# A change to a kernel

A Trainium2 kernel in raw Bass. Each change is traced through the code before it is run; then its result is given, and at the end why.

## The inputs

From the reference program:

~~~python
D_MODEL = 1024
BATCH = 1
SEQ = 512
DEPTH = 2
CHUNK = 64
MEM_LEN = 256
EPS = 1e-6
NEG_INF = -1e30
A_Q_HEADS = 8
A_KV_HEADS = 2
A_HEAD_DIM = 64
A_WINDOW = 128
A_WIN_CHUNKS = A_WINDOW // CHUNK
A_WIDTH = A_Q_HEADS * A_HEAD_DIM
B_HEADS = 4
B_KEY_DIM = 128
B_VAL_DIM = 128
B_WIDTH = B_HEADS * B_VAL_DIM
ROT_BASE = 10000.0
C_WIDTH = D_MODEL
C_CONV = 3
X_HEADS = 4
X_HEAD_DIM = D_MODEL // X_HEADS
EVEN_SPLITS = (A_WIDTH,
               A_KV_HEADS * A_HEAD_DIM,
               A_KV_HEADS * A_HEAD_DIM,
               A_WIDTH,
               B_HEADS * B_KEY_DIM,
               B_HEADS * B_KEY_DIM,
               B_WIDTH,
               B_WIDTH)
EVEN_IN = sum(EVEN_SPLITS)
EVEN_SPLIT_POINTS = tuple(int(p) for p in np.cumsum(EVEN_SPLITS)[:-1])
MIX_WIDTH = A_WIDTH + B_WIDTH
ODD_IN = 4 * C_WIDTH
N_EVEN = (DEPTH + 1) // 2
N_ODD = DEPTH // 2
DEPTH_2 = 1
POOL_WINDOWS = (2, 4, 8, 16)
POOL_GROUPS = 4
POOL_GROUP_DIM = D_MODEL // 8
MLA_HEADS = 8
def setup_inputs(seed=0):
    out = dict(first_inputs(seed))
    for name, value in second_inputs(seed + 1).items():
        if name != "x":
            out[name + "_2"] = value
    return out
def setup_inputs(seed=0):
    import zlib
    import numpy as np
    out = dict(_drawn_inputs(seed))
    spreads = {}
    factors = {'e_norm': 3.01,
     'e_sink': 64.0,
     'o_norm': 2.917,
     'o_conv_b': 3.846,
     'c_norm': 8.0,
     'c_mem_norm': 8.0,
     'gate_b_2': 6.28,
     'q_norm_g_2': 5.214,
     'kv_norm_g_2': 5.827,
     'mem_norm_g_2': 8.0,
     'b_router_group_2': 64.0,
     'b_router_expert_2': 31.384,
     'pool_scale_2': 8.0,
     'ffn_norm_g_2': 4.813}
    for name, (base, spread) in spreads.items():
        noise = np.random.default_rng([zlib.crc32(name.encode()), seed]).standard_normal(out[name].shape)
        drawn = base * np.exp(spread * noise) if base else spread * noise
        out[name] = __import__('jax').numpy.asarray(drawn.astype(out[name].dtype))
    for name, factor in factors.items():
        out[name] = (out[name] * factor).astype(out[name].dtype)
    return out
~~~

## The kernel

This version passes the check below. Parts that the changes do not touch are left out, as marked.

~~~python
from contextlib import ExitStack
import numpy as np
import concourse.bass as bass
from concourse import mybir
F32 = mybir.dt.float32
F32R = mybir.dt.float32r
I32 = mybir.dt.int32
ALU = mybir.AluOpType
ACT = mybir.ActivationFunctionType
AX = mybir.AxisListType
P = 128
T = 512
TT = T // P
D = 1024
KT = D // P
# ... lines 16 to 21 left out
BANKS = 4
# ... lines 23 to 26 left out
QUADS = EXPERTS // 4
# ... lines 28 to 55 left out
UNIT0, ACC0, RELEASE = {}, {}, []
_u = _a = _used = 0
for _name, _n, _accs, _ends in STREAM:
    UNIT0[_name], ACC0[_name] = _u, _a
# ... lines 60 to 88 left out
def build(nc, stream, x_in, mem_in, mem2_in, vectors, tables, decay, window, causal, pool_edge, positions, ident_in,
          router_w, router_b, iota_in, slot_in, before_in, w_gu, w_dn, out):
    ctx = ExitStack()
    with ctx:
# ... lines 93 to 96 left out
        X = sb("X", [P, KT, T])
        xa_hi = sb("xa_hi", [P, KT, T], F32R)
        xa_lo = sb("xa_lo", [P, KT, T], F32R)
# ... lines 100 to 102 left out
        arena = sb("arena", [P, 11264])
# ... lines 104 to 113 left out
        rck = sb("rck", [P, 4])
        nsink = sb("nsink", [P, KT])
        rcf = sb("rcf", [P, 4])
        rcq = sb("rcq", [P, 4])
# ... lines 118 to 136 left out
        ex_low = sb("ex_low", [P, KT * T])
        ex_raw = sb("ex_raw", [P, TT, D])
        def ps(name, shape):
            return ctx.enter_context(nc.psum_tensor(name, shape, F32))
        G = ps("G", [P, BANKS, T])
        S = ps("S", [P, 2, T])
        TR = ps("TR", [P, T])
        O = ps("O", [P, T])
        def V(name, j):
            return vec[:, VECTORS[name][0] + j:VECTORS[name][0] + j + 1]
# ... lines 147 to 154 left out
        lat_hi = cm_hi[:, :].rearrange("p (a b) -> p a b", a=5)
        lat_lo = cm_lo[:, :].rearrange("p (a b) -> p a b", a=5)
# ... lines 157 to 160 left out
        full = sem("acc_full")
        evac = sem("acc_evacuated")
# ... lines 163 to 166 left out
        col_full = sem("norm_cols")
        col_root = sem("norm_root")
        diag = sem("norm_diag")
        bc_full = sem("norm_bc")
# ... lines 171 to 183 left out
        dve_order = sem("dve_order")
# ... lines 185 to 244 left out
        NORMS = [("e", KT, T, KT), ("m0", KT, MEM, KT), ("c0", KT, T, KT), ("o", KT, T, KT), ("m1", KT, MEM, KT),
                 ("c1", KT, T, KT), ("fm", 2 * KT, T, KT), ("kvd", 2, T, 2), ("qd", 3, T, 3),
# ... lines 247 to 264 left out
        SU = {}
        n = 0
        for name, k in (("swa", 16), ("x0", 8), ("x1", 8), ("mla", 32), ("x2", 8)):
            SU[name] = n
# ... lines 269 to 271 left out
        for name, k in (("ag", 4), ("bg", 4), ("conv", 8), ("mla", 8), ("pool", 8), ("mem", 8)):
# ... lines 273 to 289 left out
        c_gl, c_gs, c_y32 = A(3072, 2, T), A(4096, 2, T), A(5120, 2, T)
        RBq, RBk = A(0, T), A(512, T)
        krope = A(1024, 2, T)
        cos2, sin2 = A(2048, T), A(2560, T)
        cosq, sinq = A(3072, T), A(3584, T)
        rope_pos, rope_cos, rope_sin, rope_ang, rope_turns = A(9216, T), A(9216, T), A(9728, T), A(10240, T), A(10752, T)
        maskc = A(4096, P)
        RBf = A(4224, T)
        sumsq_f, diag_f = U[:, 7, :], U[:, 6, :]
        qrope = A(4992, 2, T)
# ... lines 300 to 305 stand in the diff
        p_y32 = A(1664, 2, T)
        pooled = [A(1664, T), A(2176, T), A(7168, T), A(10624, T)]
        m2raw, q2 = A(2816, KT, MEM), A(3072, 4, T)
        k2t, v2t = A(5120, 4, MEM), A(6144, 2, T)
        P2, PT2 = A(0, 2, T), A(1024, 4, T)
        rw = A(0, KT, 36)
        r_b, r_iota = A(288, 36), A(324, 32)
        r_lg = A(356, 4, 36)
        r_t = [A(512 + 128 * i, 4, 32) for i in range(8)]
        r_s = [A(1536 + 4 * i, 4) for i in range(16)]
        r_iota64 = A(1600, 32)
        gu_w = [[A(4096, KT, 512), ex_low[:, :].rearrange("p (k n) -> p k n", k=KT)],
# ... lines 318 to 323 left out
        before = A(10624, P)
# ... lines 325 to 327 left out
        tok_hi = xa_hi[:, :, :].rearrange("p (t a) c -> p t (a c)", t=TT)
        tok_lo = xa_lo[:, :, :].rearrange("p (t a) c -> p t (a c)", t=TT)
        sel = yb_hi[:, 0:4, :].rearrange("p a b -> p (a b)")[:, 0:TT * 2 * P].rearrange("p (t s) -> p t s", t=TT)
        wsel = U[:, 6:8, :].rearrange("p a b -> p (a b)").rearrange("p (t s) -> p t s", t=TT)
        sel_t = [yb_hi[:, 4 + i, :] for i in range(2)]
        ys_hi = mem_hi.rearrange("p a b -> p (a b)").rearrange("p (a b) -> p a b", b=T)
        ys_lo = mem_lo.rearrange("p a b -> p (a b)").rearrange("p (a b) -> p a b", b=T)
        xg = U[:, 0:4, :].rearrange("p a (b c) -> p (a b) c", c=2 * P)
        hid = [U[:, 4, i * FFN:(i + 1) * FFN] for i in range(2)]
        hid_t = [U[:, 5, i * 2 * P:(i + 1) * 2 * P] for i in range(2)]
        silu_g = [RB[:, 0:2 * P], RB[:, 2 * P:4 * P]]
        pair_bank = (O, TR)
# ... lines 340 to 346 stand in the diff
        def ret_o(h):
            return O[:, :] if h % 2 == 0 else TR[:, :]
        def ret_sums(h):
            return G[:, 2 if h < 3 else 1, :]
        def x_o(j):
# ... lines 352 to 357 stand in the diff
            sp.dma_start(vec[:, :], vectors).then_inc(vec_land, 16)
            sp.dma_start(w_ring[:, 0, :], stream[0]).then_inc(landed[0], 16)
            for f in range(KT):
                sp.dma_start(X[:, f, :], x_in[:, f, :]).then_inc(x_land[f], 16)
            sp.dma_start(ident[:, :], ident_in).then_inc(boot, 16)
            sp.dma_start(cosT, tables[0]).then_inc(boot, 16)
            sp.dma_start(sinT, tables[1]).then_inc(boot, 16)
            sp.dma_start(RBm[:, :], window).then_inc(boot, 16)
            for n in range(1, RING):
                sp.dma_start(w_ring[:, n, :], stream[IN_DRAM[n]]).then_inc(landed[n], 16)
# ... lines 368 to 380 left out
            sp.wait_ge(full, ACC0["w_out"] + KT)
# ... lines 382 to 413 left out
        def _(pool):
            nc.gpsimd.memset(ones[:, :], 1.0).then_inc(consts, 1)
            nc.gpsimd.memset(eps[:, :], EPS).then_inc(consts, 1)
            def lows(first, last):
                with pool.Fori(first // RING, last // RING) as r:
# ... lines 419 to 424 left out
        def _(act):
            act.wait_ge(consts, 2)
            state = {"high": 0}
            def highs_through(n):
                while state["high"] <= min(n, LOADED_PADDED - 1):
                    m = state["high"]
                    act.wait_ge(landed[m % RING], 16 * (m // RING + 1))
                    if m >= RING:
                        kind, value = RELEASE[m - RING]
                        act.wait_ge(full if kind == "full" else used, value)
                    nc.scalar.activation(hi_ring[:, m % RING, :], w_ring[:, m % RING, :], ACT.Copy).then_inc(high, 1)
                    state["high"] += 1
            def unit_done(name, i):
                highs_through(UNIT0[name] + i + RING)
# ... lines 439 to 448 left out
            def norm_root(name, width):
                i, _, _, n, w, _ = NB[name]
                act.wait_ge(col_full, i + 1)
                nc.scalar.activation(root[:, 0:w // P], O[:, 0:w // P], ACT.Sqrt, bias=eps[:, :],
                                     scale=1.0 / width).then_inc(col_root, 1)
# ... lines 454 to 474 left out
            def gate(acc, g, logits, result, func, bias=0.0):
                act.wait_ge(evac, acc + 1)
# ... lines 477 to 527 left out
            def mem_norm(name, raw, landed_sem, gain, beside):
                for f in range(KT):
                    norm_tile(name, f, raw[:, f, :], V(gain, f), mem_hi[:, f, :], (landed_sem, 16))
# ... lines 531 to 535 left out
            def residual(stage, norm, gain, split=True):
                for f in range(KT):
                    unit_done(stage, f)
                    norm_tile(norm, f, X[:, f, :], V(gain, f) if gain else None, xa_hi[:, f, :],
                              (evac, ACC0[stage] + f + 1))
            mem_norm("m0", Umem, mem_land[0], "m_norm0", "e_out")
            residual("e_out", "c0", "c_norm0")
            def cross(i, norm):
                for name, k in ((f"k{i}", 8), (f"v{i}a", 4), (f"v{i}b", 4), (f"q{i}", 8)):
                    for j in range(k):
                        unit_done(name, j)
                        if name[0] == "k" and j == 2:
                            norm_root(norm, D)
                base = SU[f"x{i}"]
# ... lines 550 to 553 left out
                for u in range(8):
                    hp, t = divmod(u, TT)
# ... lines 556 to 562 left out
            OB = {"x0": 8, "x1": 16, "mla": 24, "x2": 32}
# ... lines 564 to 567 left out
            norm_root("o", D)
            for f in range(KT):
                for i in range(4):
                    unit_done("conv", 4 * f + i)
# ... lines 572 to 577 left out
            for i, (dst, arg) in enumerate(((cos2, rope_cos), (sin2, rope_sin))):
# ... lines 579 to 581 left out
            for f in range(KT):
                unit_done("o1", f)
                act.wait_ge(evac, ACC0["o1"] + f + 1)
                nc.scalar.activation(xa_hi[:, f, :], X[:, f, :], ACT.Identity,
# ... lines 586 to 589 left out
                nc.scalar.activation(sq[:, 0, :], X[:, f, :], ACT.Square).then_inc(xsq, 1)
                act.wait_ge(ssq, tile0 + 2 * f)
                nc.scalar.activation(sq[:, 1, :], X[:, f, :], ACT.Square, scale=V("final1", f)).then_inc(xsq, 1)
            unit_done("kvd", 0)
            act.wait_ge(col_full, i + 1)
            nc.scalar.activation(root[:, :], O[:, 0:4], ACT.Sqrt, bias=eps[:, :], scale=1.0 / D).then_inc(fm_root, 1)
            act.wait_ge(fm_mid, 1)
            nc.scalar.activation(root[:, :], fm_ss[:, :], ACT.Sqrt, bias=eps[:, :], scale=1.0 / D).then_inc(col_root, 1)
            unit_done("kvd", 1)
            for j in range(2):
                norm_tile("kvd", j, U[:, 3 + j, :], V("kv_norm", j), lat_hi[:, 3 + j, :],
                          (evac, ACC0["kvd"] + j + 1))
            unit_done("kr", 0)
            norm_root("kvd", 256)
            for j in range(3):
# ... lines 605 to 631 stand in the diff
                    norm_root("m2", D)
                unit_done("br_mla", 2 * f)
                gate(ACC0["br_mla"] + 2 * f, GB["mla"] + f, b_gl, b_gs, ACT.Sigmoid, V("gate_b1", f))
                if 2 <= f < 6:
                    for g in (2 * f - 4, 2 * f - 3):
                        norm_tile("m2", g, m2raw[:, g, :], V("m2_norm", g), mem_hi[:, g, :], (mem_land[2], 16))
                unit_done("br_mla", 2 * f + 1)
            for g in range(4):
                high_of((y_ready, YB["pooled"] + g + 1), pooled[g], yb_hi[:, g, :])
            for g in range(4):
                unit_done("k2", g)
            for j in range(4):
                unit_done("v2", j)
            unit_done("pool_w", 0)
            for g in range(4):
                high_of((evac, ACC0["pool_w"] + g + 1), p_y32[:, g % 2, :], yb_hi[:, 4 + g, :])
            def merged_high(f):
                high_of((y_ready, YB["merged"] + f + 1), U[:, f, :], xa_hi[:, f, :])
            def branch(stage, g0, bias, last=False):
                for f in range(0, KT, 2):
                    for e in range(2):
                        unit_done(stage, f // 2 * 3 + e)
                        gate(ACC0[stage] + 2 * f + e, g0 + f + e, b_gl, b_gs, ACT.Sigmoid, V(bias, f + e))
                    if last and f == KT - 2:
                        act.wait_ge(full, ACC0[stage] + 2 * f + 2)
                        for h in range(f):
                            merged_high(h)
                    unit_done(stage, f // 2 * 3 + 2)
            branch("g_pool", GB["pool"], "gate_b0")
            for j in range(4):
                unit_done("xq", j)
            base = SU["x2"]
# ... lines 664 to 667 left out
            for u in range(8):
                hp, t = divmod(u, TT)
# ... lines 670 to 672 left out
                if u == 6:
                    unit_done("g_mem", 0)
                if t == TT - 1:
                    for e in range(2):
                        j = 2 * hp + e
                        high_of((o_full, OB["x2"] + j + 1), x2_o(j), yb_hi[:, j, :])
# ... lines 679 to 686 left out
            def raw_rows(f):
                act.wait_ge(tr_full, f + 1)
                src = (O[:, :], TR[:, :])[f % 2].rearrange("p (t n) -> p t n", t=TT)
                nc.scalar.activation(ex_raw[:, :, f * P:(f + 1) * P], src, ACT.Copy).then_inc(raw_up, 1)
            for f in range(KT):
                unit_done("w_out", f)
                norm_tile("ffn", f, X[:, f, :], None, None, (evac, ACC0["w_out"] + f + 1))
                if f:
                    raw_rows(f - 1)
            norm_root("ffn", D)
# ... lines 697 to 699 left out
            for t in range(TT):
                nc.scalar.activation(tok_hi[:, t, :], ex_raw[:, t, :], ACT.Copy, scale=rc[:, t:t + 1]).then_inc(tm_hi, 1)
# ... lines 702 to 732 left out
            def round_of(rd):
                first = rd * QUADS
# ... lines 735 to 738 left out
            def squares(again, added):
                base = NB["f2"][1] + again * KT
                for f in range(KT):
# ... lines 742 to 748 left out
                    nc.scalar.activation(sq[:, f % 2, :], X[:, f, :], ACT.Square).then_inc(xsq, 1)
# ... lines 750 to 758 left out
            for f in range(KT):
                nc.scalar.activation(U[:, f, :], X[:, f, :], ACT.Identity, scale=V("final2", f)).then_inc(gained, 1)
        @block.vector
        def _(dve):
# ... lines 763 to 765 left out
            def note(ins):
                ins.then_inc(dve_order, 1)
                state["n"] += 1
            def settle():
                dve.wait_ge(dve_order, state["n"])
            def do(ins):
                note(ins)
                settle()
# ... lines 774 to 787 left out
            def norm_cols(name, dst):
                i, _, _, n, w, _ = NB[name]
                dve.wait_ge(col_root, i + 1)
                do(nc.vector.reciprocal(dst[:, 0:w // P], root[:, 0:w // P]))
                for t in range(w // P):
                    ins = nc.vector.tensor_scalar(sq[:, 0, t * P:(t + 1) * P], ident[:, :], dst[:, t:t + 1], None,
                                                  ALU.mult)
                    if t < w // P - 1:
                        note(ins)
                ins.then_inc(diag, 1)
            def norm_bc(name, dst):
                i, w = BC[name], NB[name][4]
                dve.wait_ge(bc_full, i + 1)
                nc.vector.tensor_copy(dst[:, 0:w], TR[:, 0:w]).then_inc(rb_ready, 1)
                dve.wait_ge(rb_ready, i + 1)
# ... lines 803 to 805 left out
            def take(a):
                dve.wait_ge(full, a + 1)
            def scaled(a, dst, by, w=T, done=1):
                take(a)
                nc.vector.tensor_tensor(dst, G[:, a % BANKS, 0:w], by, ALU.mult).then_inc(evac, done)
            def by_token(a, dst, col):
                take(a)
                nc.vector.tensor_scalar(dst, G[:, a % BANKS, 0:T], col, None, ALU.mult).then_inc(evac, 1)
            def rotate_pair(a, heads, cos, sin):
# ... lines 815 to 818 left out
                nc.vector.tensor_tensor(rot4[:, 3, :], pB, cos, ALU.mult).then_inc(evac, 1)
                settle()
                dve.wait_ge(evac, a + 1)
# ... lines 822 to 827 left out
                ins.then_inc(evac, 1)
                settle()
                dve.wait_ge(evac, a + 2)
            def rotated(a, cos, sin):
                take(a)
                bank = G[:, a % BANKS, :]
# ... lines 834 to 839 left out
                ins.then_inc(evac, 1)
                settle()
                dve.wait_ge(evac, a + 1)
            def maxima(u, heads, width, scale, mask=None, mask_at=0):
# ... lines 844 to 847 left out
                else:
# ... lines 849 to 852 left out
                    part = score(u, mask_at, width)
# ... lines 854 to 857 left out
            def negative_maxima(u, width, scale, mask, sink):
                dve.wait_ge(s_full, u + 1)
                for h in range(2):
                    part = score(u, h * width, (h + 1) * width)
# ... lines 862 to 866 left out
            def normalise(u, heads, width, probs, sink=False):
                dve.wait_ge(s_exp, u + 1)
                if sink:
                    do(nc.vector.tensor_tensor(den[:, at(u), 0:heads], den[:, at(u), 0:heads],
                                               esnk[:, at(u), 0:heads], ALU.add))
                do(nc.vector.reciprocal(rcp[:, at(u), 0:heads], den[:, at(u), 0:heads]))
                for h in range(heads):
                    part = prob(probs, u, h * width, (h + 1) * width)
                    ins = nc.vector.tensor_scalar(part, part, rcp[:, at(u), h:h + 1], None, ALU.mult)
                    if h < heads - 1:
                        note(ins)
                ins.then_inc(s_norm, 1)
# ... lines 879 to 900 left out
            nc.vector.tensor_tensor(ak[64:P, 1, :], G[64:P, a % BANKS, :], RB[64:P, :], ALU.mult).then_inc(evac, 1)
# ... lines 902 to 922 left out
            def swa_y(j):
# ... lines 924 to 926 left out
                nc.vector.tensor_tensor(e_y32[:, j % 2, :], O[:, :], e_gs[:, g % 2, :], ALU.mult).then_inc(y_ready, 1)
# ... lines 928 to 984 left out
            def residual(stage, norm, gain, beside=None, also=None):
                tiles = 0
                for f in range(KT):
# ... lines 988 to 991 left out
                    nc.vector.tensor_tensor(X[:, f, :], X[:, f, :], G[:, a % BANKS, :], ALU.add).then_inc(evac, 1)
# ... lines 993 to 1052 left out
            for f in range(KT):
# ... lines 1054 to 1057 left out
                dve.wait_ge(evac, a + 3)
# ... lines 1059 to 1061 left out
                do(nc.vector.scalar_tensor_tensor(c_cv, c_z[:, 0:T], V("conv_w0", f), c_cv, ALU.mult, ALU.add))
                do(nc.vector.tensor_tensor(c_cv, c_cv, c_gb, ALU.mult))
                g = GB["conv"] + f
                scaled(a + 3, c_gl[:, g % 2, :], RB[:, :])
# ... lines 1066 to 1070 left out
            residual("o_out", "c1", "c_norm1", beside="m1")
# ... lines 1072 to 1075 left out
            do(nc.vector.tensor_scalar(sin2, sin2, V("sign2", 0), None, ALU.mult))
            i, tile0, split0 = NB["fm"][0:3]
            for f in range(KT):
                take(ACC0["o1"] + f)
                nc.vector.tensor_tensor(X[:, f, :], X[:, f, :], G[:, (ACC0["o1"] + f) % BANKS, :],
                                        ALU.add).then_inc(evac, 1)
                dve.wait_ge(xhi, split0 + f + 1)
                nc.vector.scalar_tensor_tensor(xa_lo[:, f, :], X[:, f, :], fm_gain[:, f:f + 1], xa_hi[:, f, :],
# ... lines 1084 to 1095 left out
            do(nc.vector.tensor_tensor(fm_ss[:, :], O[:, 4:8], rcf[:, :], ALU.mult))
# ... lines 1097 to 1100 left out
            for t in range(TT):
                note(nc.vector.tensor_scalar(sq[:, 0, t * P:(t + 1) * P], ident[:, :], rc[:, t:t + 1], None, ALU.mult))
            for t in range(TT):
                ins = nc.vector.tensor_scalar(diag_f[:, t * P:(t + 1) * P], ident[:, :], rcf[:, t:t + 1], None,
                                              ALU.mult)
                if t < TT - 1:
                    note(ins)
            ins.then_inc(diag, 1)
            dve.wait_ge(bc_full, i + 1)
            note(nc.vector.tensor_copy(RB[:, :], TR[:, :]))
            nc.vector.tensor_copy(RBf, O[:, :]).then_inc(rb_ready, 1)
            settle()
            dve.wait_ge(rb_ready, i + 1)
            for j in range(2):
                scaled(ACC0["kvd"] + j, U[:, 3 + j, :], RB[:, :])
                norm_tile("kvd", j, U[:, 3 + j, :], V("kv_norm", j), lat_hi[:, 3 + j, :], lat_lo[:, 3 + j, :])
            note(nc.vector.tensor_tensor(cosq, cos2, RB[:, :], ALU.mult))
            do(nc.vector.tensor_tensor(sinq, sin2, RB[:, :], ALU.mult))
            a = ACC0["kr"]
            rotated(a, cosq, sinq)
            for e in range(2):
                r = slice(64 * e, 64 * e + 64)
                note(nc.vector.tensor_tensor(krope[r, e, :], sq[r, 0, :], sq[r, 1, :], ALU.subtract))
            settle()
            norm_cols("kvd", rck)
            scaled(ACC0["qd"], U[:, 0, :], RB[:, :])
            norm_bc("kvd", RBk)
            for j in range(3):
                if j:
# ... lines 1130 to 1152 stand in the diff
                    do(nc.vector.tensor_tensor(qrope[:, e, :], sq[:, 0, :], sq[:, 1, :], ALU.subtract))
                    scaled(a + 3 * e + 1, qn[:, 2 * e, :], RBq)
                    scaled(a + 3 * e + 2, qn[:, 2 * e + 1, :], RBq, done=1 if e == 0 else 3 + half)
                def top(u):
                    t = u % TT
                    maxima(base + u, 1, P * (t + 1), 192 ** -0.5, maskc, P * t)
                def mla_low(j):
# ... lines 1160 to 1172 stand in the diff
                take(a)
                if g == 0:
                    for z in (pu, pa, pb_):
                        note(nc.vector.memset(z[:, 0:16], 0.0))
                    settle()
                scaled(a, pu[:, 16:16 + T], RB[:, :])
                dve.wait_ge(evac, a + 1)
                src = pu
                for lag in range(g + 1):
                    dst = pa if src is not pa else pb_
# ... lines 1183 to 1191 left out
            for f in range(KT):
                g = GB["mla"] + f
                a = ACC0["br_mla"] + 2 * f
                scaled(a, b_gl[:, g % 2, :], RB[:, :])
                if f == KT - 1:
                    norm_cols("m2", rcm)
                dve.wait_ge(gate_done, g + 1)
                take(a + 1)
                nc.vector.tensor_tensor(U[:, f, :], G[:, (a + 1) % BANKS, :], b_gs[:, g % 2, :],
                                        ALU.mult).then_inc(evac, 1)
                if 2 <= f < 6:
                    dve.wait_ge(mem_land[2], 16)
                    for g in (2 * f - 4, 2 * f - 3):
                        norm_tile("m2", g, m2raw[:, g, :], V("m2_norm", g), mem_hi[:, g, :], mem_lo[:, g, :])
            norm_bc("m2", RBm)
            for g in range(4):
                low_of(pooled[g], yb_hi[:, g, :], yb_lo[:, g, :], y_low)
            for j in range(4):
                scaled(ACC0["k2"] + j, k2t[:, j, :], RBm[:, :], MEM)
            for m in range(MT):
                by_token(ACC0["v2"] + m, v2t[:, m, :], rcm[:, m:m + 1])
            for g in range(4):
                a = ACC0["pool_w"] + g
                take(a)
                nc.vector.tensor_scalar(p_y32[:, g % 2, :], G[:, a % BANKS, :], V("pool_scale", g), None,
                                        ALU.mult).then_inc(evac, 1)
                low_of(p_y32[:, g % 2, :], yb_hi[:, 4 + g, :], yb_lo[:, 4 + g, :], y_low)
            def branch(stage, g0, last=False):
                for f in range(0, KT, 2):
                    a = ACC0[stage] + 2 * f
                    for e in range(2):
                        scaled(a + e, b_gl[:, (g0 + f + e) % 2, :], RB[:, :])
                    if last and f == KT - 2:
                        for h in range(f):
                            low_of(U[:, h, :], xa_hi[:, h, :], xa_lo[:, h, :], y_low)
                    for e in range(2):
                        dve.wait_ge(gate_done, g0 + f + e + 1)
                        take(a + 2 + e)
                        nc.vector.tensor_tensor(b_tmp, G[:, (a + 2 + e) % BANKS, :], b_gs[:, (g0 + f + e) % 2, :],
                                                ALU.mult).then_inc(evac, 1)
                        dve.wait_ge(evac, a + 3 + e)
# ... lines 1233 to 1258 left out
            for f in range(KT):
                a = ACC0["w_out"] + f
                take(a)
                nc.vector.tensor_tensor(X[:, f, :], X[:, f, :], G[:, a % BANKS, :], ALU.add).then_inc(evac, 1)
                dve.wait_ge(evac, a + 1)
                nc.vector.tensor_scalar(U[:, f, :], X[:, f, :], V("ffn", f), None, ALU.mult).then_inc(rt_in, 1)
# ... lines 1265 to 1353 left out
            def add(it, first, last):
                for f in range(first, last):
                    dve.wait_ge(sc_full, it * KT + (f + 1))
                    dve.wait_ge(x_add, it * KT + (f + 1))
                    nc.vector.tensor_tensor(X[:, f, :], X[:, f, :], S[:, f % 2, :], ALU.add).then_inc(x_add, 1)
# ... lines 1359 to 1367 left out
            def quad(it, r, before=True, more=True, squares=False):
# ... lines 1369 to 1380 left out
                for p in range(2):
                    dve.wait_ge(st_full, it * 2 + (p + 1))
                    nc.vector.tensor_scalar(sel_t[p], G[:, 2 + p, :], 0.0, None, ALU.is_gt).then_inc(st_ready, 1)
                    nc.vector.tensor_reduce(wslot[:, p:p + 1], G[:, 2 + p, :], AX.X, ALU.add).then_inc(ws_ready, 1)
# ... lines 1385 to 1402 left out
            def round_of(rd):
                first = rd * QUADS
# ... lines 1405 to 1431 left out
        def _(pe):
            pe.wait_ge(consts, 2)
            def mm(*args, **kw):
                return nc.tensor.matmul(*args, **kw)
            def three(out_ap, n, cols, hi, lo, first, last, weights_move=False):
                wh, wl = hi_ring[:, n % RING, cols], lo_ring[:, n % RING, cols]
                for i, (w, x) in enumerate(((wh, hi), (wh, lo), (wl, hi))):
                    a, b = (x, w) if weights_move else (w, x)
                    ins = mm(out_ap, a, b, start=first and i == 0, stop=last and i == 2)
                return ins
            def bank_free(a):
                if a >= BANKS:
                    pe.wait_ge(evac, a - BANKS + 1)
            def unit_ready(n):
                pe.wait_ge(low, n + 1)
            def tile(name, i, hi, lo, w=T, acc=None, k0=0, k=KT, part=0, ready=None):
                n = UNIT0[name] + i
                a = ACC0[name] + i if acc is None else acc
                unit_ready(n)
                bank_free(a)
                for kk in range(k):
                    if ready:
                        pe.wait_ge(*ready(kk))
                    b = part * k + kk
                    ins = three(G[:, a % BANKS, 0:w], n, slice(b * P, (b + 1) * P), hi[:, k0 + kk, 0:w],
                                lo[:, k0 + kk, 0:w], kk == 0, kk == k - 1)
                ins.then_inc(full, 1)
            def first_two(name, hi, lo, ready, cut, bank_ready=None):
                for ks in (range(cut), range(cut, KT)):
                    for i in range(2):
# ... lines 1462 to 1467 left out
                        for kk in ks:
                            pe.wait_ge(*ready(kk))
                            ins = three(G[:, a % BANKS, :], n, slice(kk * P, (kk + 1) * P), hi[:, kk, :],
                                        lo[:, kk, :], kk == 0, kk == KT - 1)
                        if ks[-1] == KT - 1:
                            ins.then_inc(full, 1)
            def piece(name, i, hi, lo, ks):
                n, a = UNIT0[name] + i, ACC0[name] + i
                if ks[0] == 0:
                    unit_ready(n)
                    bank_free(a)
                for kk in ks:
                    ins = three(G[:, a % BANKS, :], n, slice(kk * P, (kk + 1) * P), hi[:, kk, :], lo[:, kk, :],
                                kk == 0, kk == KT - 1)
                if ks[-1] == KT - 1:
                    ins.then_inc(full, 1)
            def wide(name, units, tiles, hi, lo, k0=0, k=KT, beside=None):
                a = ACC0[name]
                for t in range(tiles):
                    bank_free(a + t)
                per = k // units
                for i in range(units):
                    n = UNIT0[name] + i
                    unit_ready(n)
                    for t in range(tiles):
                        for q in range(per):
                            kk = i * per + q
                            ins = three(G[:, (a + t) % BANKS, :], n, slice(q * T, (q + 1) * T),
                                        hi[:, k0 + kk, t * P:(t + 1) * P], lo[:, k0 + kk, t * P:(t + 1) * P],
                                        kk == 0, kk == k - 1, True)
                        if i == units - 1:
                            ins.then_inc(full, 1)
                    if i < units - 1:
                        ins.then_inc(used, 1)
                    if beside and i == 0:
                        beside()
            def norm_cols(name):
                i, base, _, n, w, _ = NB[name]
                pe.wait_ge(ssq, base + n)
                for t in range(w // P):
                    ins = mm(O[:, t:t + 1], sumsq[:, t * P:(t + 1) * P], ones[:, 0:1], start=True, stop=True)
                ins.then_inc(col_full, 1)
            def norm_bc(name):
                i, w = BC[name], NB[name][4]
                pe.wait_ge(diag, i + 1)
                mm(TR[:, 0:w], ones[:, :], sq[:, 0, 0:w], start=True, stop=True).then_inc(bc_full, 1)
# ... lines 1514 to 1527 left out
            def scores_free(u):
                if u >= 4:
                    pe.wait_ge(s_exp, u - 2 if u < SU["x0"] and at(u) == 2 else u - 3)
# ... lines 1531 to 1543 left out
            def values_by_token():
                pe.wait_ge(evac, ACC0["e_av"] + 1)
# ... lines 1546 to 1549 left out
            def swa_scores(u):
                j, t = divmod(u, TT)
                scores_free(u)
                k0 = max(0, t - 1) * P
# ... lines 1554 to 1573 left out
            for u in range(4):
                pe.wait_ge(evac, ACC0["e_bv"] + u + 1)
                swa_scores(u)
            tile("e_ag", 0, xa_hi, xa_lo)
# ... lines 1578 to 1592 left out
            def ret_sum(h):
                pe.wait_ge(evac, ACC0["e_bg"] + (1 if h < 3 else 4))
# ... lines 1595 to 1597 left out
                mm(ret_sums(h), ones[:, :], sq[:, 0, :], start=True, stop=True).then_inc(rsum, 1)
# ... lines 1599 to 1620 left out
            def project(stage, hi, lo, base, sems, cut, beside=None):
                first_two(stage, hi, lo, lambda kk: (sems, base + kk + 1), cut,
# ... lines 1623 to 1632 left out
            def cross(i, norm_name):
                for j in range(KT):
# ... lines 1635 to 1637 left out
                    if j == 4:
                        norm_bc(norm_name)
                wide(f"v{i}a", 4, MT, mem_hi, mem_lo)
                wide(f"v{i}b", 4, MT, mem_hi, mem_lo)
                for j in range(KT):
                    tile(f"q{i}", j, xa_hi, xa_lo)
                base = SU[f"x{i}"]
                ob = {0: 8, 1: 16}[i]
                def scores(u):
                    hp, t = divmod(u, TT)
                    if u in (0, 2, 3, 4):
                        pe.wait_ge(evac, ACC0[f"q{i}"] + {0: 4, 2: 5, 3: 6, 4: 8}[u])
                    scores_free(base + u)
                    for h in range(2):
                        for d in range(2):
                            j = 2 * (2 * hp + h) + d
                            ins = mm(score(base + u, h * MEM, (h + 1) * MEM), U[:, j, t * P:(t + 1) * P],
                                     xk[:, j, :], start=d == 0, stop=d == 1)
                    ins.then_inc(s_full, 1)
                def values(j):
                    hp, h = divmod(j // 2, 2)
# ... lines 1659 to 1662 left out
                    for m in range(MT):
                        ins = mm(x_o(j), xv[:, m, j * P:(j + 1) * P], xPT[hp][:, 2 * h + m, :],
# ... lines 1665 to 1678 left out
            tile("conv", 0, xa_hi, xa_lo, ready=low_ready("o"))
            norm_cols("o")
            tile("conv", 1, xa_hi, xa_lo)
            norm_bc("o")
            for i in range(2, 32):
                tile("conv", i, xa_hi, xa_lo)
            project("o_out", yb_hi, yb_lo, YL["conv"], y_low, KT - 1, beside="m1")
            cross(1, "c1")
            project("o1", yb_hi, yb_lo, 8, o_free, KT - 2)
            tile("kvd", 0, xa_hi, xa_lo, ready=low_ready("fm"))
            i, tile0 = NB["fm"][0], NB["fm"][1]
            pe.wait_ge(ssq, tile0 + 2 * KT)
            for e, total in enumerate((sumsq[:, :], sumsq_f)):
                for t in range(TT):
                    ins = mm(O[:, 4 * e + t:4 * e + t + 1], total[:, t * P:(t + 1) * P], ones[:, 0:1],
                             start=True, stop=True)
            ins.then_inc(col_full, 1)
            tile("kvd", 1, xa_hi, xa_lo)
            pe.wait_ge(diag, i + 1)
            mm(TR[:, :], ones[:, :], sq[:, 0, :], start=True, stop=True)
            mm(O[:, :], ones[:, :], diag_f, start=True, stop=True).then_inc(bc_full, 1)
            tile("kr", 0, xa_hi, xa_lo)
            pe.wait_ge(rb_ready, i + 1)
            norm_cols("kvd")
            tile("qd", 0, xa_hi, xa_lo)
            norm_bc("kvd")
            for j in range(1, 3):
# ... lines 1706 to 1721 stand in the diff
                        n, c = UNIT0[f"uq{half}"] + b // BLOCKS, b % BLOCKS
                        unit_ready(n)
                        ins = three(G[:, a % BANKS, :], n, slice(c * P, (c + 1) * P), lat_hi[:, kk, :],
                                    lat_lo[:, kk, :], kk == 0, kk == 2)
# ... lines 1726 to 1732 stand in the diff
                    q, w = slice(t * P, (t + 1) * P), P * (t + 1)
# ... lines 1734 to 1757 stand in the diff
                tile("br_mla", 2 * f + 1, yb_hi, yb_lo,
                     ready=(lambda kk: (o_free, 16 + kk + 1)) if f == 0 else None)
                if f == KT - 2:
                    norm_cols("m2")
            norm_bc("m2")
            for j in range(4):
                tile("k2", j, mem_hi, mem_lo, MEM)
            wide("v2", 4, MT, mem_hi, mem_lo)
            for g in range(4):
                tile("pool_w", 0, yb_hi, yb_lo, acc=ACC0["pool_w"] + g, k0=g, k=1, part=g,
                     ready=lambda kk: (y_low, YL["pooled"] + g + 1))
            def branch(stage, k0, ready, begun=0):
                for f in range(0, KT, 2):
                    a = ACC0[stage] + 2 * f
                    for e in range(2):
                        if f + e >= begun:
                            tile(stage, f // 2 * 3 + e, xa_hi, xa_lo, acc=a + e)
                    for e in range(2):
                        tile(stage, f // 2 * 3 + 2, yb_hi, yb_lo, acc=a + 2 + e, k0=k0, k=4, part=e, ready=ready)
            branch("g_pool", 4, lambda kk: (y_low, YL["y_pool"] + kk + 1))
            for j in range(4):
                tile("xq", j, xa_hi, xa_lo)
            pe.wait_ge(rb_ready, NB["m2"][0] + 1)
            base = SU["x2"]
            def scores2(u):
                hp, t = divmod(u, TT)
                if u in (0, 2, 3):
                    pe.wait_ge(evac, ACC0["xq"] + (2, 2, 3, 4)[u])
                scores_free(base + u)
                for h in range(2):
                    j = 2 * hp + h
                    ins = mm(score(base + u, h * MEM, (h + 1) * MEM), q2[:, j, t * P:(t + 1) * P],
# ... lines 1790 to 1793 left out
            for u in range(8):
# ... lines 1795 to 1797 left out
                hp, t = divmod(u, TT)
# ... lines 1799 to 1802 left out
                piece("g_mem", e, xa_hi, xa_lo, ks)
                if t == TT - 1:
                    pe.wait_ge(pt_ready, base + u + 1)
                    for h in range(2):
# ... lines 1807 to 1809 left out
                        for m in range(MT):
                            ins = mm(x2_o(j), v2t[:, m, j * P:(j + 1) * P], PT2[:, 2 * h + m, :],
                                     start=m == 0, stop=m == MT - 1)
                        ins.then_inc(o_full, 1)
            branch("g_mem", 0, lambda kk: (o_free, 24 + kk + 1), begun=2)
            def router(kk):
                pe.wait_ge(rt_in, kk + 1)
                for t in range(TT):
                    ins = mm(S[:, 0, t * 36:(t + 1) * 36], U[:, kk, t * P:(t + 1) * P], rw[:, kk, :],
                             start=kk == 0 and t == 0, stop=kk == KT - 1 and t == TT - 1)
                if kk == KT - 1:
# ... lines 1821 to 1845 left out
            mm(S[:, 1, P:2 * P], ones[:, :], assigned, start=True, stop=True).then_inc(rk_full, 1)
# ... lines 1847 to 1870 left out
            def scatter(it, first, last):
                for p in range(2):
                    pe.wait_ge(ys_l, it * 4 + (2 * p + first // 4 + 1))
# ... lines 1874 to 1933 left out
            def round_of(rd):
                first = rd * QUADS
# ... lines 1936 to 1958 left out
def lay_out_stream(i):
# ... lines 1960 to 1983 left out
    pool, qd, kvd, kr, xq, g0, g1, g2 = split(i["w_in_2"][0], (512, 384, 256, 64, 512, D, D, D))
    out += units(qd) + units(kvd)
    out += units(np.tile(kr, (1, 2))) + units(np.tile(np.roll(kr, 32, axis=1), (1, 2)))
    uq = i["w_uq_2"][0].reshape(384, 8, 192)
    for half in range(2):
        out += units(i["w_uv_2"][0][:, half * T:(half + 1) * T], T)
        uk = i["w_uk_2"][0][:, half * T:(half + 1) * T]
# ... lines 1991 to 2053 left out
def kernel(**inputs):
# ... lines 2055 to 2079 left out
    args = [nc.dram_tensor(f"in_{k}_dram", v.shape, mybir.dt.from_np(v.dtype), kind="ExternalInput").ap() for k, v in arrays.items()]
# ... lines 2081 to 2089 left out
~~~

## The check

Each version is built for the chip and then run in the instruction-level simulator with its race detector on. The run must end, and the outputs must be finite and agree with the reference within bounds. A version can fail by a data race, a semaphore race, a deadlock, NaN or inf, wrong values, a read of memory that it has not written, or a refusal by the build. The simulator fills memory that was never written with NaN and refuses most reads of bytes that still belong to an earlier tile.

## Change 1, to the kernel above

~~~diff
--- before.py
+++ after.py
@@ -300,6 +300,8 @@
         vh = A(6016, 4, T)
         mP, mPT = A(8064, 2, T), A(9088, 4, T)
         qn, kn = U[:, 0:4, :], U[:, 4:8, :]
+        vh1 = ex_raw[:, 2:4, :].rearrange("p a b -> p (a b)").rearrange("p (h c) -> p h c", h=4)
+        kn1 = ex_low[:, 4 * T:KT * T].rearrange("p (h c) -> p h c", h=4)
         b_gl, b_gs, b_tmp = A(8064, 2, T), A(9088, 2, T), A(10112, T)
         pu, pa, pb_ = A(0, T + 16), A(528, T + 16), A(1056, T + 16)
         edge = A(1600, 4, 16)
@@ -340,7 +342,10 @@
         def at(u):
             return u % 4
         def score(u, lo, hi):
-            first = ACC0["e_ag"] + u // TT if u < SU["x0"] else 3 if u >= SU["x2"] else 0
+            if u < SU["x0"]:
+                first = ACC0["e_ag"] + u // TT
+            else:
+                first = 3 if u >= SU["x2"] else 1 if u >= SU["mla"] else 0
             return S[:, at(u), lo:hi] if at(u) < 2 else G[:, (first + at(u)) % BANKS, lo:hi]
         def prob(probs, u, lo, hi):
             return probs[:, at(u), lo:hi] if at(u) < 2 else sq[:, at(u) - 2, lo:hi]
@@ -352,6 +357,8 @@
             return (O[:, :], G[:, 0, :], G[:, 1, :], O[:, :], TR[:, :], G[:, 0, :], G[:, 1, :], O[:, :])[j]
         def x2_o(j):
             return (O[:, :], G[:, 0, :], TR[:, :], O[:, :])[j]
+        def beside_bank(n):
+            return 2 - n % 2
         block = ctx.enter_context(nc.Block())
         @block.sync
         def _(sp):
@@ -605,27 +612,32 @@
                 unit_done("qd", j)
                 norm_tile("qd", j, U[:, j, :], V("q_norm", j), lat_hi[:, j, :], (evac, ACC0["qd"] + j + 1))
             base = SU["mla"]
+            unit_done("uv0", 0)
+            norm_root("qd", 384)
+            unit_done("uk0", 0)
             for half in range(2):
-                for name, k in ((f"uv{half}", 1), (f"uk{half}", 1), (f"uq{half}", 3)):
-                    for j in range(k):
-                        unit_done(name, j)
-                        if name == "uv0":
-                            norm_root("qd", 384)
+                unit_done(f"uq{half}", 0)
                 def one(u):
                     exps(base + u, 1, P * (u % TT + 1), 192 ** -0.5, mP)
                 for u in range(3):
                     one(16 * half + u)
+                for j in range(1, 3):
+                    unit_done(f"uq{half}", j)
                 for u in range(16 * half, 16 * half + 16):
                     t = u % TT
                     copy_t(base + u, mPT[:, 0:t + 1, t * P:(t + 1) * P], P * (t + 1), True)
                     if u + 3 < 16 * half + 16:
                         one(u + 3)
+                    if u % 16 == 10:
+                        unit_done("pool" if half else "uv1", 0)
                     if t == TT - 1:
                         j = u // TT
                         high_of((o_full, OB["mla"] + j + 1), O[:, :], yb_hi[:, j, :])
+                if half == 0:
+                    unit_done("uk1", 0)
             act.dma_start(edge, pool_edge).then_inc(edge_land, 16)
             act.dma_start(m2raw, mem2_in).then_inc(mem_land[2], 16)
-            for g in range(4):
+            for g in range(1, 4):
                 unit_done("pool", g)
             for f in range(KT):
                 if f == KT - 1:
@@ -1130,23 +1142,26 @@
                     scaled(ACC0["qd"] + j, U[:, j, :], RB[:, :])
                 norm_tile("qd", j, U[:, j, :], V("q_norm", j), lat_hi[:, j, :], lat_lo[:, j, :])
             base = SU["mla"]
+            for t in range(TT):
+                by_token(ACC0["uv0"] + t, vh[:, t, :], rck[:, t:t + 1])
+            norm_cols("qd", rcq)
+            for j in range(4):
+                scaled(ACC0["uk0"] + j, kn[:, j, :], RBk)
+            norm_bc("qd", RBq)
+            note(nc.vector.tensor_tensor(cosq, cos2, RBq, ALU.mult))
+            do(nc.vector.tensor_tensor(sinq, sin2, RBq, ALU.mult))
+            def beside(n):
+                a = ACC0["uv1"] + n
+                take(a)
+                bank = G[:, beside_bank(n), :]
+                if n < TT:
+                    nc.vector.tensor_scalar(vh1[:, :, n * P:(n + 1) * P], bank.rearrange("p (h d) -> p h d", h=4),
+                                            rck[:, n:n + 1], None, ALU.mult).then_inc(evac, 1)
+                else:
+                    nc.vector.tensor_tensor(kn1[:, n - TT, :], bank, RBk, ALU.mult).then_inc(evac, 1)
             for half in range(2):
                 if half:
                     dve.wait_ge(o_full, 24 + 4)
-                for t in range(TT):
-                    by_token(ACC0[f"uv{half}"] + t, vh[:, t, :], rck[:, t:t + 1])
-                if half == 0:
-                    norm_cols("qd", rcq)
-                for j in range(4):
-                    scaled(ACC0[f"uk{half}"] + j, kn[:, j, :], RBk)
-                    if half:
-                        for f in range(2 * j, 2 * j + 2):
-                            note(nc.vector.scalar_tensor_tensor(X[:, f, :], X[:, f, :], V("final1", f), RBf,
-                                                                ALU.mult, ALU.mult))
-                if half == 0:
-                    norm_bc("qd", RBq)
-                    note(nc.vector.tensor_tensor(cosq, cos2, RBq, ALU.mult))
-                    do(nc.vector.tensor_tensor(sinq, sin2, RBq, ALU.mult))
                 a = ACC0[f"uq{half}"]
                 for e in range(2):
                     rotated(a + 3 * e, cosq, sinq)
@@ -1160,13 +1175,22 @@
                     low_of(O[:, :], yb_hi[:, j, :], yb_lo[:, j, :], o_free)
                 for u in range(3):
                     top(16 * half + u)
+                normalise(base + 16 * half, 1, P, mP)
                 for u in range(16 * half, 16 * half + 16):
-                    normalise(base + u, 1, P * (u % TT + 1), mP)
+                    if u + 1 < 16 * half + 16:
+                        normalise(base + u + 1, 1, P * ((u + 1) % TT + 1), mP)
                     if u + 3 < 16 * half + 16:
                         top(u + 3)
                     if u % TT == 1 and u > 16 * half + 1:
                         mla_low(u // TT - 1)
+                    if half == 0 and u % 2 == 1:
+                        beside(u // 2)
+                    if half and u % 2 == 1:
+                        f = u % 16 // 2
+                        note(nc.vector.scalar_tensor_tensor(X[:, f, :], X[:, f, :], V("final1", f), RBf,
+                                                            ALU.mult, ALU.mult))
                 mla_low(4 * half + 3)
+            settle()
             dve.wait_ge(edge_land, 16)
             for g in range(4):
                 a = ACC0["pool"] + g
@@ -1706,16 +1730,35 @@
                 tile("qd", j, xa_hi, xa_lo)
             base = SU["mla"]
             pe.wait_ge(rb_ready, NB["kvd"][0] + 1)
+            wide("uv0", 1, TT, lat_hi, lat_lo, 3, 2)
+            norm_cols("qd")
+            for j in range(4):
+                tile("uk0", 0, lat_hi, lat_lo, acc=ACC0["uk0"] + j, k0=3, k=2, part=j)
+            norm_bc("qd")
+            def beside(half, p):
+                if half:
+                    piece("pool", p // KT, xa_hi, xa_lo, [p % KT])
+                    return
+                t, kk = divmod(p, 2)
+                bank = G[:, beside_bank(t), :]
+                if kk == 0:
+                    pe.wait_ge(evac, ACC0["uv1"] + max(0, t - 1))
+                    unit_ready(UNIT0["uv1"] if t < TT else UNIT0["uk1"])
+                if t < TT:
+                    rows_of = slice(t * P, (t + 1) * P)
+                    ins = three(bank, UNIT0["uv1"], slice(kk * T, (kk + 1) * T), lat_hi[:, 3 + kk, rows_of],
+                                lat_lo[:, 3 + kk, rows_of], kk == 0, kk == 1, True)
+                else:
+                    b = 2 * (t - TT) + kk
+                    ins = three(bank, UNIT0["uk1"], slice(b * P, (b + 1) * P), lat_hi[:, 3 + kk, :],
+                                lat_lo[:, 3 + kk, :], kk == 0, kk == 1)
+                if kk == 1:
+                    ins.then_inc(full, 1)
             for half in range(2):
-                wide(f"uv{half}", 1, TT, lat_hi, lat_lo, 3, 2)
-                if half == 0:
-                    norm_cols("qd")
-                for j in range(4):
-                    tile(f"uk{half}", 0, lat_hi, lat_lo, acc=ACC0[f"uk{half}"] + j, k0=3, k=2, part=j)
-                if half == 0:
-                    norm_bc("qd")
                 for i, j in enumerate(UQ_ORDER):
                     a = ACC0[f"uq{half}"] + i
+                    if half and i == 1:
+                        pe.wait_ge(evac, a - 1)
                     bank_free(a)
                     for kk in range(3):
                         b = 3 * j + kk
@@ -1726,7 +1769,7 @@
                     ins.then_inc(full, 1 if i < 5 else 3 + half)
                 def queries_ready(u):
                     if u % 16 in (0, 2, 3, 8, 12):
-                        pe.wait_ge(evac, ACC0[f"uq{half}"] + {0: 2, 2: 3, 3: 4, 8: 5, 12: 6}[u % 16])
+                        pe.wait_ge(evac, ACC0[f"uq{half}"] + {0: 2, 2: 4, 3: 5, 8: 5, 12: 6}[u % 16])
                 def scores(u):
                     h, t = divmod(u, TT)
                     hh = h % 4
@@ -1734,24 +1777,29 @@
                     queries_ready(u)
                     scores_free(base + u)
                     s = score(base + u, 0, w)
-                    mm(s, qn[:, hh, q], kn[:, hh, 0:w], start=True, stop=False)
+                    keys = kn1 if half else kn
+                    mm(s, qn[:, hh, q], keys[:, hh, 0:w], start=True, stop=False)
                     mm(s, qrope[:, hh // 2, q], krope[:, hh % 2, 0:w], start=False, stop=True).then_inc(s_full, 1)
                 for u in range(4):
                     scores(16 * half + u)
+                for p in range(2):
+                    beside(half, p)
                 for u in range(16 * half, 16 * half + 16):
                     transposed(base + u, mP, u % TT + 1)
                     if u + 4 < 16 * half + 16:
                         scores(u + 4)
+                    if u % 16 < 14:
+                        beside(half, u % 16 + 2)
                     if u % TT == TT - 1:
                         h = u // TT
                         pe.wait_ge(pt_ready, base + u + 1)
                         if h:
                             pe.wait_ge(o_free, 16 + h)
                         for kt in range(TT):
-                            ins = mm(O[:, kt * P:T], vh[:, kt, (h % 4) * P:(h % 4 + 1) * P], mPT[:, kt, kt * P:T],
-                                     start=kt == 0, stop=kt == TT - 1)
+                            v = vh1[:, h % 4, kt * P:(kt + 1) * P] if half else vh[:, kt, h * P:(h + 1) * P]
+                            ins = mm(O[:, kt * P:T], v, mPT[:, kt, kt * P:T], start=kt == 0, stop=kt == TT - 1)
                         ins.then_inc(o_full, 1)
-            for g in range(4):
+            for g in range(2, 4):
                 tile("pool", g, xa_hi, xa_lo)
             for f in range(KT):
                 tile("br_mla", 2 * f, xa_hi, xa_lo)
~~~

### Trace

1. The diff, hunk by hunk.
 - `vh1` is the upper half of `ex_raw` viewed as [P,4,512]. `kn1` is columns 2048..4095 of `ex_low`, also [P,4,512].
 - `score`: `first` becomes 1 for the mla units, so their two G banks move.
 - `beside_bank(n)` returns 2 or 1.
 - ACT: uv0 and uk0 leave the half loop. `unit_done` for uv1, uk1 and pool 0 moves into or behind the attention loop, and pool starts from 1.
 - DVE: uv0/uk0 work is hoisted. New `beside(n)` writes `vh1` and `kn1`. The `X *= final1 * RBf` instructions move from uk1 into the half 1 loop. `normalise` runs one unit ahead, and a `settle()` follows the loop.
 - PE: uv0/uk0 are hoisted, and uv1, uk1 and pool 0..1 become pieces between score units. An extra `evac` wait is added, `queries_ready` thresholds change for units 2 and 3, keys and values switch in half 1, and pool tiles start at 2.

2. Are the moved score banks free? `G[:, (first + at(u)) % BANKS, ...]` with first 1 gives bank 3 for at 2 and bank 0 for at 3. The old thresholds {2: 3, 3: 4} for banks 2 and 3 fit uq starting at bank 0. Unit 2 now needs uq accumulator i=3 evacuated (evac +4) and unit 3 needs i=4, which is in bank 0 (evac +5). The new map says `2: 4, 3: 5`. This closes.

3. Can the half 0 pieces land in an occupied bank? p=0 waits `evac >= ACC0["uv1"]`, meaning every uq0 evacuation, the last one carrying 3. Here t=0 uses bank 2 and t=1 uses bank 1. At t=2, bank 2 again, the wait is uv1+1, so n=0 has left; t=7 waits uv1+6, so n=5 has left bank 1. The score banks are 3 and 0, so they are disjoint. In half 1, i=0 uses bank 0, and i=1 uses bank 1, last held by n=7; `pe.wait_ge(evac, a - 1)` is evac >= uq1, so n=7 is out.

4. Do the half 1 pool pieces fit? uq1 signals 5 + 4 = 9, so pool 0 has bank 1 and pool 1 has bank 2. `bank_free` asks for uq1+6 and uq1+7, both met only by the final jump to uq1+9. The 16 pieces are p=0,1 ahead of the loop and p=2..15 for local u=0..13, giving two full tiles of 8. Pool 2 and 3 take banks 3 and 0 after the last scores were consumed, which `pt_ready` for unit 31 implies.

5. Can PE and DVE wait on each other? PE at u=2 (p=4) needs evac uv1+1, from DVE `beside(0)` at u=1. That follows `normalise(2)` and `top(4)`. Scores 4 were issued by PE at u=0, and exp 2 was issued ahead of the ACT loop. `beside(0)` needs the full increment of p=1, which PE issued before its loop. In general DVE n at u=2n+1 needs p=2n+1, issued at PE u=2n-1. The last is n=7 at u=15, with p=15 issued at u=13. ACT's `unit_done("uv1", 0)` at u=10 needs p=7, issued at PE u=5. There is no cycle in the printed lines; RING and the SP waits are left out.

6. Who writes the new operands before they are read? `vh1[:, :, n*P:(n+1)*P]` takes a bank viewed [P,4,128], and PE reads `vh1[:, h % 4, kt*P:(kt+1)*P]`: same head and token block, four writes n=0..3. `kn1[:, n - TT, :]` is filled for n=4..7. Half 1 scores wait evac uq1+2, after all eight. Other users of `ex_raw` and `ex_low` at this time stand in lines left out, so nothing is concluded about them. Printed `raw_rows` writes `ex_raw` only from the w_out loop on.

7. Does the early `normalise` disturb a probability slot? Slots repeat every four units. ACT issues exp u+3 after `copy_t(u)`, so unit u-1's transposes are already behind it. `normalise(u+1)` touches a slot whose exp is complete by its `s_exp` wait. This closes.

8. The moved X scaling: what does it read, and how long do those bytes live? In half 1, `if half and u % 2 == 1:` issues `scalar_tensor_tensor(X[:, f, :], X[:, f, :], V("final1", f), RBf, ...)` with f = u % 16 // 2: u=17 gives f=0, u=29 gives f=6, u=31 gives f=7. `RBf = A(4224, T)` occupies arena words 4224..4735. Previously these instructions ran beside uk1, before half 1's rotations with their `settle()`.

9. Who writes words 4224..4735 next? `m2raw = A(2816, KT, MEM)` is 8 × 256 = 2048 words, 2816..4863, so it covers all of RBf. It is written by `act.dma_start(m2raw, mem2_in)`, issued directly after ACT's attention loop. ACT's last wait there is `high_of((o_full, OB["mla"] + j + 1), ...)` with j=7, on PE's eighth value product.

10. Is the f=7 read ordered before that DMA? PE's last product needs `pt_ready` for unit 31, which needs transposes of unit 31, which need `s_norm` of unit 31. With the new lookahead, `normalise(base + 31)` is issued at DVE iteration u=30. At u=31 both `normalise` and `top` are skipped, then the f=7 instruction is issued. So the chain DVE s_norm → PE → ACT → DMA leaves DVE before f=7. The f=7 instruction increments only `dve_order`, through `note`; the added `settle()` is a DVE wait and ACT waits on no such count. `mla_low(7)` follows f=7 and its signal goes to `o_free`, which ACT does not await before the DMA.

11. Could another edge cover it? The f=6 read at u=29 is covered: `normalise(31)` contains `do(reciprocal)`, whose settle counts f=6 before `s_norm` fires. f=7 has no such successor. `high_of` is left out, but its printed argument is only the `o_full` pair. The edge DMA waits on nothing in the printed code. The Trainium skill's architecture page says engines run in parallel and synchronise only through semaphores, so being likely to finish early is not an order.

12. Other overlaps of the same DMA: sin2 (its words 2816..3071) is last read by DVE in the product that fills sinq, ahead of both halves, and cosq, sinq and maskc (3072..4223) are last read by DVE in the rotations and in `top(31)` at u=28, ahead of `normalise(31)`. `edge` at 1600..1663 lies on krope, whose PE reads precede the awaited product. Only the RBf read of f=7 is open.

13. Forecast: banks, counts and the new buffers close on the printed lines. The DVE read of RBf for f=7 against the ACT-issued DMA into `m2raw` has no semaphore path on any schedule. Timing will probably leave the numbers right, so a race report is expected, not wrong values.

Verdict before the run: it fails with a data race (chance of passing: 6 in 100).

### Result

The version failed with a data race.

~~~text
RaceCondition: Single-core race (core 0)
WRITE(arena) without proper synchronization with prior op READ(arena) which is DVE instruction #976, but this WRITE is only synchronized with DVE instructions through #975. The current op is SDMA packets on HWDGE queue of Activation (qActDynamicHW) engines 0,1,2,3,4,5,6,7,8,9,10,11,12,13,14,15 (#6 on engine 0).
Prior Instruction I-4505 : DVE TensorScalarPtr out=[dt.float32@X_set+3584:[[4096, 128], [1, 512]]] in=[dt.float32@X_set+3584:[[4096, 128], [1, 512]], dt.float32@vec_set+87:[[163, 128], [1, 1]], dt.float32@arena_set+4224:[[11264, 128], [1, 512]]] op0=AluOpType.mult reverse0=False op1=AluOpType.mult reverse1=False apply_transpose=False is_tensor_scalar_addr=False is_scalar_tensor_tensor=True is_tensor_tensor_scan=False negate_second_output=False  update:S[dve_order]++1
Current Instruction I-2025 : ACT DMACopy out=[dt.float32@arena_set+2816:[[11264, 128], [1, 2048]]] in=[dt.float32@in_mem2_in_dram_set:[[2048, 128], [1, 2048]]] queue=qActDynamicHW mode=Copy oob_is_err=True cce_op=AluOpType.bypass single_packet=False ant_dge_precooked=True  update:S[mem_landed2]+=16
~~~

## Trying a fix

Step 10 found this fault. `X_set+3584` is 7 × 512, hence f=7; `arena_set+4224` is `RBf`; I-2025 is the `m2raw` load from word 2816. DVE #976 is that unsignalled read. The repair must put it ahead of a settle inside `normalise(base + 31)`.

~~~diff
--- before.py
+++ after.py
@@ -1178,4 +1178,8 @@
                 normalise(base + 16 * half, 1, P, mP)
                 for u in range(16 * half, 16 * half + 16):
+                    if half and u % 2 == 0:
+                        f = u % 16 // 2
+                        note(nc.vector.scalar_tensor_tensor(X[:, f, :], X[:, f, :], V("final1", f), RBf,
+                                                            ALU.mult, ALU.mult))
                     if u + 1 < 16 * half + 16:
                         normalise(base + u + 1, 1, P * ((u + 1) % TT + 1), mP)
@@ -1186,8 +1190,4 @@
                     if half == 0 and u % 2 == 1:
                         beside(u // 2)
-                    if half and u % 2 == 1:
-                        f = u % 16 // 2
-                        note(nc.vector.scalar_tensor_tensor(X[:, f, :], X[:, f, :], V("final1", f), RBf,
-                                                            ALU.mult, ALU.mult))
                 mla_low(4 * half + 3)
             settle()
~~~

At u=30 the f=7 instruction now precedes `normalise(base + 31)`, whose `do(reciprocal)` settles it before `s_norm` rises; PE's transposes and product and ACT's `o_full` wait then carry that order to the DMA. All eight tiles are still scaled once and no count changes. The risk is a second fault behind the first, in left-out users of `ex_raw` and `ex_low` or in later buffer reuse. Chance of passing: 85 in 100.

The patched version passed the check.

The run confirms that the order was missing and that the patch supplies it; the patched version was not run on a chip. It cures the fault and keeps the pieces and the lookahead, though all eight scalings now precede `normalise`, where f=7 alone needed it. "unsignalled" is false: the read increments `dve_order`, for which ACT does not wait. "must" is too strong: an ACT wait on a DVE signal issued after f=7 would also serve.

## Why change 1 failed

Before the change the scaling ran beside uk1, ahead of the half 1 rotations with their `settle()`, so every later DVE signal covered it. The deciding rule comes from the message and the Trainium skill's architecture page: engines synchronise only through semaphores. On a chip nothing orders the pair, but the DMA sits behind several PE and ACT steps, so DVE would likely finish first (not run).

The trace in hindsight. The forecast was right. Step 10 decided it, and step 11 correctly exempts f=6; the message's limit of #975 fits that. Recounted: RBf ends at 4224 + 512 - 1 = 4735, and m2raw ends at 2816 + 2048 - 1 = 4863.

Steps 5, 6, 10 and 11 rested partly on left-out lines: RING and the SP waits, other users of `ex_raw` and `ex_low`, and the body of `high_of`. The message shows that the DMA is ordered behind DVE #975, but not which ACT wait carries that order: `copy_t` for unit 31, whose body is also left out, could carry it as well as `high_of`. The patched version keeps the banks, pieces and new buffers, so the other doubts are settled for the simulator only.

To carry over. When a producer's signal is moved a trip ahead in a loop, other reads are placed in that loop, and the next writer of the bytes they read is issued by another engine, check that each of those reads, down to the last trip's, still precedes a signal on which that writer depends; a later wait on the reader's own engine orders nothing for that writer unless the writer depends on a signal sent after that wait.
